# A change to a kernel

A Trainium2 kernel in Tile. Each change is traced through the code before it is run; then its result is given, and at the end why.

## The inputs

From the reference program:

~~~python
D_MODEL = 1024
BATCH = 1
SEQ = 1024
DEPTH = 1
CHUNK = 64
MIX_W = D_MODEL
FOX_W = MIX_W // 2
LRU_W = MIX_W - FOX_W
FOX_HEADS = 8
FOX_HD = FOX_W // FOX_HEADS
LRU_BLOCKS = 8
LRU_BW = LRU_W // LRU_BLOCKS
LRU_C = 8.0
CONV_K = 4
D_FF = 4 * D_MODEL
Q_BLOCK = 128
LN_EPS = 1e-5
DN_ALPHA = (2.0 * DEPTH) ** 0.25
DN_BETA = (8.0 * DEPTH) ** -0.25
Q_OFF = 0
K_OFF = Q_OFF + FOX_W
V_OFF = K_OFF + FOX_W
LX_OFF = V_OFF + FOX_W
LG_OFF = LX_OFF + LRU_W
FG_OFF = LG_OFF + LRU_W
IN_COLS = FG_OFF + FOX_HEADS
kernel_name = "fox_rglru_macaron_deepnorm_block"
_drawn_inputs = setup_inputs
def setup_inputs(seed: int = 0) -> dict:
    key = jax.random.key(seed)
    ks = iter(jax.random.split(key, 32))
    f32 = jnp.float32
    def nrm(shape, scale):
        return jax.random.normal(next(ks), shape, f32) * scale
    d_in, d_ff = D_MODEL ** -0.5, D_FF ** -0.5
    x = jax.random.normal(next(ks), (BATCH, SEQ, D_MODEL), f32)
    w_in = nrm((DEPTH, D_MODEL, IN_COLS), d_in)
    w_in = w_in.at[:, :, V_OFF:V_OFF + FOX_W].multiply(DN_BETA)
    a0 = jax.random.uniform(next(ks), (DEPTH, LRU_W), f32, 0.9, 0.999)
    p = a0 ** (1.0 / LRU_C)
    lru_lambda = jnp.log(p) - jnp.log1p(-p)
    return {
        "x": x,
        "ffn1_w_gate": nrm((DEPTH, D_MODEL, D_FF), d_in),
        "ffn1_w_up": nrm((DEPTH, D_MODEL, D_FF), d_in),
        "ffn1_w_down": nrm((DEPTH, D_FF, D_MODEL), d_ff * DN_BETA),
        "ln1_g": 1.0 + nrm((DEPTH, D_MODEL), 0.02),
        "ln1_b": nrm((DEPTH, D_MODEL), 0.02),
        "w_in": w_in,
        "b_forget": 3.0 + nrm((DEPTH, FOX_HEADS), 0.1),
        "conv_w": nrm((DEPTH, CONV_K, LRU_W), CONV_K ** -0.5),
        "conv_b": nrm((DEPTH, LRU_W), 0.02),
        "rg_wa": nrm((DEPTH, LRU_BLOCKS, LRU_BW, LRU_BW), LRU_BW ** -0.5),
        "rg_ba": nrm((DEPTH, LRU_BLOCKS, LRU_BW), 0.02),
        "rg_wx": nrm((DEPTH, LRU_BLOCKS, LRU_BW, LRU_BW), LRU_BW ** -0.5),
        "rg_bx": nrm((DEPTH, LRU_BLOCKS, LRU_BW), 0.02),
        "lru_lambda": lru_lambda,
        "w_out": nrm((DEPTH, MIX_W, D_MODEL), (MIX_W ** -0.5) * DN_BETA),
        "ln2_g": 1.0 + nrm((DEPTH, D_MODEL), 0.02),
        "ln2_b": nrm((DEPTH, D_MODEL), 0.02),
        "ffn2_w_gate": nrm((DEPTH, D_MODEL, D_FF), d_in),
        "ffn2_w_up": nrm((DEPTH, D_MODEL, D_FF), d_in),
        "ffn2_w_down": nrm((DEPTH, D_FF, D_MODEL), d_ff * DN_BETA),
        "ln3_g": 1.0 + nrm((DEPTH, D_MODEL), 0.02),
        "ln3_b": nrm((DEPTH, D_MODEL), 0.02),
    }
def setup_inputs(seed=0):
    import zlib
    import numpy as np
    out = dict(_drawn_inputs(seed))
    spreads = {}
    factors = {'ln1_g': 2.671,
     'b_forget': 64.0,
     'rg_ba': 30.05,
     'rg_bx': 28.697,
     'ln2_g': 2.831,
     'ln2_b': 2.847,
     'ln3_g': 7.538,
     'ln3_b': 7.769}
    for name, (base, spread) in spreads.items():
        noise = np.random.default_rng([zlib.crc32(name.encode()), seed]).standard_normal(out[name].shape)
        drawn = base * np.exp(spread * noise) if base else spread * noise
        out[name] = __import__('jax').numpy.asarray(drawn.astype(out[name].dtype))
    for name, factor in factors.items():
        out[name] = (out[name] * factor).astype(out[name].dtype)
    return out
~~~

## The kernel

This version passes the check below. Parts that the changes do not touch are left out, as marked.

~~~python
import math
from contextlib import ExitStack, contextmanager
import concourse.bass as bass
import concourse.tile as tile
from concourse import mybir
from concourse._compat import with_exitstack
from concourse.masks import make_identity
F32 = mybir.dt.float32
F32R = mybir.dt.float32r
I32 = mybir.dt.int32
AF = mybir.ActivationFunctionType
ALU = mybir.AluOpType
PSUM = bass.MemoryType.PSUM
DRAM = bass.MemoryType.DRAM
P = 128
D = 1024
T = 1024
FF = 4096
KT = D // P
NT = T // P
H = 512
FOX = 512
HEADS = 8
Q_OFF, K_OFF, V_OFF, LX_OFF, LG_OFF, FG_OFF = 0, 512, 1024, 1536, 2048, 2560
ALPHA = 2.0 ** 0.25
EPS = 1e-5
VW = 256 + 2 * HEADS
GELU_C = math.sqrt(2.0 / math.pi)
def f32(ap):
    return ap.bitcast(F32)
class Block:
    def __init__(self, ctx, tc):
        self.tc, self.nc, self.ctx = tc, tc.nc, ctx
        self.n = 0
        self.A = {}
        def pool(name, bufs=1, **kw):
            return ctx.enter_context(tc.tile_pool(name=name, bufs=bufs, **kw))
        self.const = pool("const")
        self.rawp = pool("rawp", 2)
        self.rowp = pool("rowp", NT)
        self.small = pool("small", 4)
        self.dram = pool("scr", 1, space=DRAM)
        nc = self.nc
        self.ident = self.const.tile([P, P], F32, name="ident")
        make_identity(nc, self.ident)
        self.eps = self.const.tile([P, 1], F32, name="eps")
        nc.vector.memset(self.eps, EPS)
    @contextmanager
    def pool(self, name, bufs=1, **kw):
        with self.tc.tile_pool(name=self.nm(name), bufs=bufs, reuse_waits="tile", **kw) as p:
            yield p
    @contextmanager
    def banks(self):
        with self.pool("bank", 8, space=PSUM) as ps:
            yield lambda: ps.tile([P, H], F32, tag="b", name=self.nm("b"))
    def row(self):
        return self.rowp.tile([P, D], F32, tag="row", name=self.nm("row"))
    def rows(self):
        r = {i: self.row() for j in range(4) for i in (j, j + 4)}
        return [r[i] for i in range(NT)]
    def open_acc(self, src):
        self.acc = self.rows()
        for i in range(NT):
            self.nc.gpsimd.dma_start(self.acc[i], src[i * P:(i + 1) * P, :])
            self.scale_acc(i)
    def scale_acc(self, i):
        self.nc.gpsimd.tensor_scalar(self.acc[i], self.acc[i], ALPHA, 1.0, op0=ALU.mult, op1=ALU.mult)
    @contextmanager
    def psum(self):
        with self.pool("psS", 2, space=PSUM) as self.psS, self.pool("psA", 4, space=PSUM) as self.psA:
            yield
    def nm(self, s):
        self.n += 1
        return f"{s}_{self.n}"
    def s_tile(self):
        return self.psS.tile([P, 2, H], F32, tag="s", name=self.nm("s"))
    def s_banks(self):
        s = self.s_tile()
        return iter([s[:, 0, :], s[:, 1, :]]).__next__
    def a_tile(self):
        return self.psA.tile([P, H], F32, tag="a", name=self.nm("a"))
    def raw(self, shape):
        return self.rawp.tile(shape, F32, tag="raw", name=self.nm("raw"))
    def split(self, src, shape, pool, tag):
        nc = self.nc
        hi = pool.tile(shape, F32R, tag=tag, name=self.nm("hi"))
        lo = pool.tile(shape, F32R, tag=tag, name=self.nm("lo"))
        nc.scalar.copy(hi, src)
        nc.vector.tensor_tensor(lo, src, f32(hi), ALU.subtract)
        return hi, lo
    def split_ws(self, src, k):
        hi, lo = (self.wsp.tile([P, 4 * VW], F32R, tag="ws", name=self.nm("w"))[:, 0:D].rearrange("p (k c) -> p k c", k=k) for _ in range(2))
        self.nc.scalar.copy(hi, src)
        self.nc.vector.tensor_tensor(lo, src, f32(hi), ALU.subtract)
        return hi, lo
    def mm3(self, out, lhs, rhs, first, last):
        mm = self.nc.tensor.matmul
        (ah, al), (bh, bl) = lhs, rhs
        mm(out, ah, bh, start=first, stop=False)
        mm(out, ah, bl, start=False, stop=False)
        mm(out, al, bh, start=False, stop=last)
    def open_xT(self, pool):
        self.xT = [
            tuple(pool.tile([P, KT, H], F32R, name=self.nm(f"xT{half}{part}")) for part in "hl")
            for half in range(2)
        ]
# ... lines 107 to 115 left out
        for pt, k0, k1 in groups:
# ... lines 117 to 122 left out
    def load_gb(self, g, b):
        gb = self.raw([P, 2, D])
        for j, v in enumerate((g, b)):
            self.nc.sync.dma_start(gb[:, j, :], bass.AP(tensor=v.tensor, offset=v.offset, ap=[[0, P], [1, D]]))
        self.nc.gpsimd.tensor_scalar(gb[:, 0, :], gb[:, 0, :], -1.0, 1.0, op0=ALU.mult, op1=ALU.mult)
        return gb
    def layer_norm(self, i, gb):
        nc, v = self.nc, self.nc.vector
        a = self.acc[i]
        st = self.small.tile([P, 2, 6], F32, tag="st", name=self.nm("st"))
        for j in range(2):
            v.bn_stats(st[:, j, :], a[:, j * H:(j + 1) * H])
        s = self.small.tile([P, 8], F32, tag="ln", name=self.nm("ln"))
# ... lines 136 to 146 left out
        else:
            v.scalar_tensor_tensor(a, a, y, gb[:, 1, :], op0=ALU.mult, op1=ALU.add)
    def project(self, out, w, half, wsl=slice(0, P)):
        for k in range(KT):
            self.mm3(out, (w[0][:, k, wsl], w[1][:, k, wsl]), tuple(x[:, k, :] for x in self.xT[half]), k == 0, k == KT - 1)
    def down_tile(self, i, f_tiles, scale, halves=(0, 1)):
        ts = slice(i * P, (i + 1) * P)
        for d in halves:
            ds = slice(d * H, (d + 1) * H)
            pa = self.a_tile()
            for n, (h, w) in enumerate(f_tiles):
                self.mm3(pa, tuple(v[:, ts] for v in h), tuple(v[:, ds] for v in w), n == 0, n == len(f_tiles) - 1)
            self.nc.vector.scalar_tensor_tensor(self.acc[i][:, ds], pa, scale, self.acc[i][:, ds], op0=ALU.mult, op1=ALU.add)
    def down(self, f_tiles, scale, gb=None, after=None):
        for i in range(NT):
            self.down_tile(i, f_tiles, scale)
            if gb is not None:
                self.layer_norm(i, gb)
                if 2 <= i < 6:
                    after(i - 2)
        if gb is not None:
            for i in range(4, NT):
                after(i)
    def open_blocks(self, pool, names):
        for n in names:
            t = tuple(pool.tile([P, KT if n == "1" else 4, H], F32R, name=self.nm("A" + n)) for _ in range(2))
            if n == "1":
                self.A["11"] = tuple(v[:, 0:4, :] for v in t)
                self.A["12"] = tuple(v[:, 4:KT, :] for v in t)
            else:
                self.A[n] = t
    def transposed(self, rows, bank):
        out = []
        for g in range(2):
            pt = bank()
            for k in range(4):
                c = (4 * g + k) * P
                self.nc.tensor.transpose(pt[:, k * P:(k + 1) * P], rows[:, c:c + P], self.ident)
            out.append(pt.rearrange("p (k t) -> p k t", t=P))
        return out
    def block_parts(self, name, j, src, eng=None):
        hi, lo = (t[:, :, j * P:(j + 1) * P] for t in self.A[name])
        self.nc.scalar.copy(hi, src)
        (eng or self.nc.vector).tensor_tensor(lo, src, f32(hi), ALU.subtract)
    def blocks_1(self, j, rows, bank):
        a11, a12 = self.transposed(rows, bank)
        self.block_parts("11", j, a11)
        self.block_parts("12", j, a12)
    def blocks_2(self, j, rows1, rows2, bank, tp):
        nc, v = self.nc, self.nc.vector
        a11, a12 = self.transposed(rows1, bank)
        a21, a22 = self.transposed(rows2, bank)
        t21, t22, s1, s2 = (tp.tile([P, 4, P], F32, tag="t", name=self.nm("t")) for _ in range(4))
        nc.scalar.copy(t21, a21)
        v.tensor_tensor(s1, a22, t21, ALU.add)
        self.block_parts("s1", j, s1)
        v.tensor_tensor(s2, s1, a11, ALU.subtract)
        self.block_parts("s2", j, s2, nc.gpsimd)
        v.tensor_tensor(t22, a12, s2, ALU.subtract)
        self.block_parts("s4", j, t22, nc.gpsimd)
        v.tensor_tensor(t21, a11, t21, ALU.subtract)
        self.block_parts("s3", j, t21, nc.gpsimd)
        self.block_parts("22", j, a22)
    def gate_up(self, wg, wu, h_d, bank, tp, wsp, blocks_2, aside=None):
        nc, v = self.nc, self.nc.vector
        A = self.A
        views = [w.rearrange("(k p) f -> p k f", p=P) for w in (wg, wu)]
        def weights(pair, n, w):
            r = self.raw([P, KT, 2 * P])
            nc.sync.dma_start(r, views[n][:, :, pair * 2 * P:(pair + 1) * 2 * P])
            b11, b12 = r[:, 0:4, 0:P], r[:, 0:4, P:]
            b21, b22 = r[:, 4:KT, 0:P], r[:, 4:KT, P:]
            def parts(src):
                return self.split(src, [P, 4, P], wsp, "ws")
            def less(x, y):
                t = tp.tile([P, 4, P], F32, tag="t", name=self.nm("t"))
                v.tensor_tensor(t, x, y, ALU.subtract)
                return t
            w["11"] = parts(b11)
            if pair == 0:
                w["21"] = parts(b21)
                yield
            t1 = less(b12, b11)
            w["t1"] = parts(t1)
            t2 = less(b22, t1)
            w["t2"] = parts(t2)
            w["22"] = parts(b22)
            w["t3"] = parts(less(b22, b12))
            if pair:
                w["21"] = parts(b21)
            w["t4"] = parts(less(b21, t2))
            yield
        def product(out, w, a):
            for k in range(4):
                self.mm3(out, tuple(t[:, k, :] for t in w), tuple(t[:, k, :] for t in a), k == 0, k == 3)
        def halves(n):
            t = [self.row() for _ in range((n + 1) // 2)]
            return [t[k // 2][:, k % 2 * H:(k % 2 + 1) * H] for k in range(n)]
        class Matrix:
            def __init__(m, w, c):
                m.w, m.c = w, c
                m.p1, m.p5 = halves(2)
            def copy(m, out, n, a):
                x = bank()
                product(x, m.w[n], A[a])
                nc.scalar.copy(out, x)
            def plus(m, out, n, a, y):
                x = bank()
                product(x, m.w[n], A[a])
                v.tensor_tensor(out, x, y, ALU.add)
            def first(m):
                m.copy(m.p1, "11", "11")
            def second(m):
                m.plus(m.c[0], "21", "12", m.p1)
            def others(m):
                (u,), (c11, c12, c21, c22) = halves(1), m.c
                m.copy(m.p5, "t1", "s1")
                m.plus(u, "t2", "s2", m.p1)
                v.tensor_tensor(c12, u, m.p5, ALU.add)
                m.plus(c12, "22", "s4", c12)
                m.plus(u, "t3", "s3", u)
                v.tensor_tensor(c22, u, m.p5, ALU.add)
                yield
                m.plus(c21, "t4", "22", u)
        def silu(g):
            for t in g:
                nc.scalar.activation(t, t, AF.Silu)
        NP = FF // P // 2
        for pair in range(NP):
            wgu = [{}, {}]
            steps = [weights(pair, n, w) for n, w in enumerate(wgu)]
            for x in steps:
                next(x)
            gate = Matrix(wgu[0], None)
            gate.c = g = halves(4)
            if pair:
                h = [self.row() for _ in range(2)]
                up = Matrix(wgu[1], None)
            else:
                up = Matrix(wgu[1], None)
                h = [self.row() for _ in range(2)]
            up.c = [h[n][:, m * H:(m + 1) * H] for m in range(2) for n in range(2)]
            if pair == 0:
                for k, step in enumerate((gate.first, gate.second, up.first, up.second)):
                    step()
                    blocks_2(k)
                for x in steps:
                    next(x)
                for m in (gate, up):
                    list(m.others())
                    if m is gate:
                        silu(g)
            else:
                for m in (gate, up):
                    m.first()
                    for _ in m.others():
                        m.second()
                    if m is gate:
                        silu(g)
            for x, y in zip(up.c, g):
# ... lines 307 to 312 left out
    def down_ffn(self, wd, h_d, ln, after):
# ... lines 314 to 316 left out
        NF = FF // P
        chunks = [[2 * c, 2 * c + 1] for c in range(NF // 2 - 2)] + [list(range(NF - 4, NF))]
        with self.pool("dn_raw", 2) as rp, self.pool("dn_w", 8) as wp, self.pool("dn_h", 10) as hp:
            for chunk in chunks:
                tiles = []
                for f0 in chunk[::2]:
                    pairs = []
                    for src, pool in ((h_v, hp), (wd_v, wp)):
                        own = pool is hp or chunk is chunks[-1]
                        r = rp.tile([P, 2, D], F32, tag="r", name=self.nm("r")) if own else self.raw([P, 2, D])
                        nc.sync.dma_start(r, src[:, f0:f0 + 2, :])
                        pairs.append([self.split(r[:, j, :], [P, D], pool, "p") for j in range(2)])
                    tiles += list(zip(*pairs))
# ... lines 330 to 333 left out
    def log1p_exp_neg_abs(self, pool, x, shape):
        nc = self.nc
        e, z, z2, s = (pool.tile(shape, F32, name=self.nm("lp")) for _ in range(4))
        nc.scalar.activation(e, x, AF.Abs)
        nc.scalar.activation(e, e, AF.Exp, scale=-1.0)
# ... lines 339 to 348 left out
    def mixer_consts(self, conv_w, conv_b, wa, ba, wx, bx, lam, b_forget, w_in):
        nc, c = self.nc, self.const
        self.cw = c.tile([P, 4, 4], F32, name="cw")
        for k in range(4):
            nc.gpsimd.dma_start(self.cw[:, :, k], conv_w[k].rearrange("(c p) -> p c", p=P))
        vecs = []
        for nme, v in (("cb", conv_b), ("hba", ba.rearrange("b j -> (b j)")), ("hbx", bx.rearrange("b j -> (b j)")), ("lam", lam)):
            t = c.tile([P, 4], F32, name=nme)
            nc.gpsimd.dma_start(t, v.rearrange("(c p) -> p c", p=P))
            vecs.append(t)
        self.cb, self.hba, self.hbx, lam_t = vecs
        for t in (self.hba, self.hbx):
            nc.vector.tensor_scalar(t, t, 0.5, None, op0=ALU.mult)
        self.sp2 = c.tile([P, 4], F32, name="sp2")
        self.spm4 = c.tile([P, 4], F32, name="spm4")
        l1p = self.log1p_exp_neg_abs(c, lam_t, [P, 4])
        nc.vector.tensor_scalar(lam_t, lam_t, -1.0, 0.0, op0=ALU.mult, op1=ALU.max)
        nc.vector.tensor_tensor(l1p, l1p, lam_t, ALU.add)
        nc.vector.tensor_scalar(self.sp2, l1p, 2.0, None, op0=ALU.mult)
        nc.vector.tensor_scalar(self.spm4, l1p, -4.0, None, op0=ALU.mult)
        self.gate_src = [w.rearrange("(c two) i j -> two c i j", two=2) for w in (wa, wx)]
        self.gate_raw = c.tile([P, 2, P], F32, name="gate_raw")
        nc.gpsimd.memset(self.gate_raw, 0.0)
        self.bf = c.tile([P, HEADS], F32, name="bf")
        nc.gpsimd.dma_start(self.bf, bass.AP(tensor=b_forget.tensor, offset=b_forget.offset, ap=[[0, P], [1, HEADS]]))
        wr = c.tile([P, KT, HEADS], F32, name="wfr")
        nc.gpsimd.dma_start(wr, w_in.rearrange("(k p) f -> p k f", p=P)[:, :, FG_OFF:FG_OFF + HEADS])
        self.fgz = c.tile([P, NT, HEADS], F32, name="fgz")
        self.wf = wr
        self.tri = c.tile([P, P], F32, name="tri")
        self.ones = c.tile([P, P], F32, name="ones")
        nc.gpsimd.memset(self.ones, 1.0)
        nc.gpsimd.affine_select(self.tri, self.ones, pattern=[[1, P]], compare_op=ALU.is_ge, fill=0.0, base=0, channel_multiplier=-1)
    def gate_w(self, c, tp):
        raw = self.gate_raw
        for n, src in enumerate(self.gate_src):
            for b in range(2):
                self.nc.gpsimd.dma_start(raw[b * 64:(b + 1) * 64, n, b * 64:(b + 1) * 64], src[b, c])
        return self.split(raw, [P, 2, P], tp, "gw")
    def lru(self, c, half, s, tp, mix, state):
        nc, v = self.nc, self.nc.vector
        def tmp(tag, shape=(P, H), dt=F32):
            return tp.tile(list(shape), dt, tag=tag, name=self.nm(tag))
        zx = tp.tile([P, H + 3], F32, tag="zx", name=self.nm("zx"))
        if half == 0:
            v.memset(zx[:, 0:3], 0.0)
        else:
            v.tensor_copy(zx[:, 0:3], state["z"])
        nc.scalar.copy(zx[:, 3:], s[:, 0, :])
        if half == 0:
            state["z"] = self.small.tile([P, 3], F32, tag="zc", name=self.nm("zc"))
            v.tensor_copy(state["z"], zx[:, H:H + 3])
        g = tmp("g")
        nc.scalar.activation(g, s[:, 1, :], AF.Square)
        nc.gpsimd.tensor_scalar(g, g, 0.044715, 1.0, op0=ALU.mult, op1=ALU.add)
        v.tensor_tensor(g, g, s[:, 1, :], ALU.mult)
        nc.scalar.activation(g, g, AF.Tanh, scale=GELU_C)
        v.scalar_tensor_tensor(g, g, 1.0, s[:, 1, :], op0=ALU.add, op1=ALU.mult)
        u = tmp("u")
        v.tensor_scalar(u, zx[:, 3:], self.cw[:, c, 3:4], self.cb[:, c:c + 1], op0=ALU.mult, op1=ALU.add)
        for k in (2, 1, 0):
            v.scalar_tensor_tensor(u, zx[:, k:k + H], self.cw[:, c, k:k + 1], u, op0=ALU.mult, op1=ALU.add)
        uh, ul = tmp("ua", dt=F32R), tmp("ue", dt=F32R)
        nc.scalar.copy(uh, u)
        v.tensor_tensor(ul, u, f32(uh), ALU.subtract)
        gates = []
        for n in range(2):
            pa = self.a_tile()
            self.mm3(pa, tuple(w[:, n, :] for w in state["w"]), (uh, ul), True, True)
            gates.append(pa)
        t, tg, a, e = tmp("t"), tmp("tg"), tmp("ua"), tmp("ue")
        nc.scalar.activation(t, gates[0], AF.Tanh, bias=self.hba[:, c:c + 1], scale=0.5)
        nc.scalar.activation(tg, gates[1], AF.Tanh, bias=self.hbx[:, c:c + 1], scale=0.5)
        nc.scalar.activation(a, t, AF.Exp, bias=self.spm4[:, c:c + 1], scale=self.spm4[:, c:c + 1])
        nc.scalar.activation(t, t, AF.Tanh, bias=self.sp2[:, c:c + 1], scale=self.sp2[:, c:c + 1])
        v.tensor_scalar(a, a, 0.5, 0.5, op0=ALU.mult, op1=ALU.add)
        v.scalar_tensor_tensor(e, t, 1.0, a, op0=ALU.add, op1=ALU.mult)
        v.scalar_tensor_tensor(e, e, 2.0, a, op0=ALU.subtract, op1=ALU.mult)
        v.scalar_tensor_tensor(a, t, 1.0, e, op0=ALU.subtract, op1=ALU.mult)
        v.scalar_tensor_tensor(tg, tg, 1.0, u, op0=ALU.add, op1=ALU.mult)
        v.tensor_tensor(tg, tg, e, ALU.mult)
        nc.scalar.activation(t, t, AF.Sqrt)
        v.tensor_tensor(tg, tg, t, ALU.mult)
        v.tensor_tensor_scan(e, a, tg, 0.0 if half == 0 else state["h"], ALU.mult, ALU.add)
        if half == 0:
            state["h"] = self.small.tile([P, 1], F32, tag="hc", name=self.nm("hc"))
            v.tensor_copy(state["h"], e[:, H - 1:H])
        v.scalar_tensor_tensor(g, g, -0.5, e, op0=ALU.mult, op1=ALU.mult)
        hs = slice(half * H, (half + 1) * H)
        nc.scalar.copy(mix[0][:, hs], g)
        v.tensor_tensor(mix[1][:, hs], g, f32(mix[0][:, hs]), ALU.subtract)
    def forget(self):
        nc, v, c, z = self.nc, self.nc.vector, self.const, self.fgz
        l1p = self.log1p_exp_neg_abs(c, z, [P, NT, HEADS])
        v.scalar_tensor_tensor(z, z, 0.0, l1p, op0=ALU.min, op1=ALU.subtract)
        pre = l1p
        v.memset(pre[:, 0, :], 0.0)
        for i in range(1, NT):
            v.tensor_tensor(pre[:, i, :], pre[:, i - 1, :], z[:, i - 1, :], ALU.add)
        pc = self.a_tile()
        nc.tensor.matmul(pc[:, 0:64], self.tri, z.rearrange("p i h -> p (i h)"), start=True, stop=False)
        nc.tensor.matmul(pc[:, 0:64], self.ones, pre.rearrange("p i h -> p (i h)"), start=False, stop=True)
        v.tensor_copy(z.rearrange("p i h -> p (i h)"), pc[:, 0:64])
        pt = self.a_tile()
        nc.tensor.transpose(pt[0:64, 0:P], z.rearrange("p i h -> p (i h)"), self.ident)
        ct = c.tile([64, P], F32, name="ct")
        v.tensor_copy(ct, pt[0:64, 0:P])
        self.cum_d = self.dram.tile([HEADS, T], F32, name="cum_d")
        for i in range(NT):
            nc.gpsimd.dma_start(self.cum_d[:, i * P:(i + 1) * P], ct[i * HEADS:(i + 1) * HEADS, :])
    def mixer_in(self, w_in):
        nc = self.nc
        wv = w_in.rearrange("(k p) f -> p k f", p=P)
        self.q_d, self.k_d = (self.dram.tile([HEADS, 2, 64, T], F32, name=f"{n}_d") for n in "qk")
        self.v_d = self.dram.tile([HEADS, T, P], F32, name="v_d")
        self.mix_lru = []
        def load(off):
            r = self.raw([P, KT, 2 * P])
            nc.sync.dma_start(r, wv[:, :, off:off + 2 * P])
            return r
        def parts(r, j):
            return self.split_ws(r[:, :, j * P:(j + 1) * P], KT)
        with self.tc.tile_pool(name="lru_t", bufs=1, reuse_waits="tile") as tp, \
                self.tc.tile_pool(name="lru_g", bufs=4, reuse_waits="tile") as gp, \
                self.tc.tile_pool(name="ev", bufs=3, reuse_waits="tile") as ev:
            def lru_half(j, half):
                s = self.s_tile()
                self.project(s[:, 0, :], lw[j][0], half)
                self.project(s[:, 1, :], lw[j][1], half)
                self.lru(2 * cc + j, half, s, tp, mixes[j], states[j])
            def qk_half(j, half):
                s = self.s_tile()
                hs = slice(half * H, (half + 1) * H)
                for n, (w, scale, dst) in enumerate(zip(qw[j], (-0.125, 1.0), (self.q_d, self.k_d))):
                    self.project(s[:, n, :], w, half)
                    hl = [ev.tile([P, H], F32R, tag="ev", name=self.nm("ev")) for _ in range(2)]
                    nc.scalar.activation(hl[0], s[:, n, :], AF.Copy, scale=scale)
                    nc.vector.scalar_tensor_tensor(hl[1], s[:, n, :], scale, f32(hl[0]), op0=ALU.mult, op1=ALU.subtract)
                    h0 = 2 * (2 * cc + j)
                    for l in range(2):
                        nc.sync.dma_start(dst[h0:h0 + 2, l, :, hs], f32(hl[l]))
            def v_tile(i):
                pa = self.a_tile()
                ts = slice((i % 4) * P, (i % 4 + 1) * P)
                xh, xl = (x[:, :, ts] for x in self.xT[i // 4])
                width = VW if cc == 0 else 256
                for k in range(KT):
                    wh, wl = (w[:, k % 4, :] for w in vw[k // 4])
                    nc.tensor.matmul(pa[:, 0:width], xh[:, k, :], wh[:, 0:width], start=k == 0, stop=False)
                    nc.tensor.matmul(pa[:, 0:256], xh[:, k, :], wl[:, 0:256], start=False, stop=False)
                    nc.tensor.matmul(pa[:, 0:width], xl[:, k, :], wh[:, 0:width], start=False, stop=k == KT - 1)
                if cc == 0:
                    z = self.fgz[:, i, :]
                    nc.vector.tensor_tensor(z, pa[:, 256:256 + HEADS], self.bf, ALU.add)
                    nc.vector.tensor_tensor(z, z, pa[:, 256 + HEADS:VW], ALU.add)
                hl = ev.tile([P, 4, 2, 64], F32R, tag="ev", name=self.nm("evv"))
                pv = pa[:, 0:256].rearrange("p (h d) -> p h d", h=4)
                for par in range(2):
                    hi, lo = hl[:, par::2, par, :], hl[:, par::2, 1 - par, :]
                    nc.scalar.copy(hi, pv[:, par::2, :])
                    nc.vector.tensor_tensor(lo, pv[:, par::2, :], f32(hi), ALU.subtract)
                nc.sync.dma_start(self.v_d[4 * cc:4 * cc + 4, i * P:(i + 1) * P].rearrange("h t d -> t h d"),
                                  f32(hl.rearrange("p h l d -> p h (l d)")))
            for cc in range(2):
                lraw = [load(LX_OFF + cc * 256), load(LG_OFF + cc * 256)]
                mixes = [tuple(self.hp.tile([P, T], F32R, tag="h", name=self.nm("mix")) for _ in range(2)) for _ in range(2)]
                states = [{"w": self.gate_w(2 * cc + j, gp)} for j in range(2)]
                lw = [[parts(r, j) for r in lraw] for j in range(2)]
                for half in range(2):
                    lru_half(0, half)
                    lru_half(1, half)
                qraw = [load(Q_OFF + cc * 256), load(K_OFF + cc * 256)]
                qw = []
                for j in range(2):
                    qw.append([parts(r, j) for r in qraw])
                    for half in range(2):
                        qk_half(j, half)
                r = load(V_OFF + cc * 256)
                vw = []
                for g in range(2):
                    ks = slice(4 * g, 4 * g + 4)
                    hi, lo = (self.wsp.tile([P, 4, VW], F32R, tag="ws", name=self.nm("wv")) for _ in range(2))
# ... lines 531 to 541 left out
                self.mix_lru += mixes
    def out_w(self, w_out, row0):
        w = []
        wv = w_out.rearrange("(f p) d -> p f d", p=P)
        for c in range(2):
            r = self.raw([P, 2, D])
            f0 = row0 // P + 2 * c
            self.nc.sync.dma_start(r, wv[:, f0:f0 + 2, :])
            for j in range(2):
                w.append(tuple(t[:, 0, :] for t in self.split_ws(r[:, j:j + 1, :], 1)))
        return w
    def attention(self, w_out, mixp):
# ... lines 554 to 557 left out
        with self.pool("att_p", 3) as pp, self.pool("att_t", 1) as tp, self.pool("att_pt", 6) as ptp, self.pool("att_qk", 2) as qkp:
            def load(h):
                q, kh, kl = (qkp.tile([P, T], F32R, tag=t, name=self.nm(t)) for t in ("q", "kh", "kl"))
                vt = qkp.tile([P, NT, P], F32R, tag="v", name=self.nm("v"))
                cum = qkp.tile([P, T], F32, tag="cum", name=self.nm("cum"))
                nc.sync.dma_start(f32(q), self.q_d[h].rearrange("l d t -> (l d) t"))
                for j in range(2):
                    rows = slice(64 * j, 64 * j + 64)
                    nc.sync.dma_start(f32(kh[rows]), self.k_d[h, 0])
                    nc.sync.dma_start(f32(kl[rows]), self.k_d[h, 1])
                nc.sync.dma_start(f32(vt), self.v_d[h].rearrange("(j p) d -> p j d", p=P))
                row = self.cum_d[h:h + 1, :]
                nc.sync.dma_start(cum, bass.AP(tensor=row.tensor, offset=row.offset, ap=[[0, P], [1, T]]))
                return q, kh, kl, vt, cum
            def probs(h, i):
# ... lines 573 to 582 left out
                p = pp.tile([P, T], F32, tag="p", name=self.nm("p"))
                nc.gpsimd.affine_select(cum[:, ts], cum[:, ts], pattern=[[-1, P]], compare_op=ALU.is_ge, fill=1e30, base=0, channel_multiplier=1)
                m = self.small.tile([P, 4], F32, tag="m", name=self.nm("m"))
# ... lines 586 to 590 left out
            def to_pT(h, i, p):
                if i % 2:
                    pts[h, i // 2] = [tuple(ptp.tile([P, 4, 256], F32R, tag="pt", name=self.nm("pt")) for _ in range(2))
# ... lines 594 to 604 left out
            def values(h, qt):
# ... lines 606 to 618 left out
                if b:
# ... lines 620 to 622 left out
                    if qt == 0 and h < HEADS - 1:
                        for l in range(2):
                            nc.sync.dma_start(mix_d[h // 2][l], f32(mixes[h // 2][l]))
            heads, pts, ps, outs, mixes = {}, {}, {}, {}, {}
            mix_d = [self.dram.tile([2, P, T], F32, name=f"mix{c}_d") for c in range(3)]
            units = [(h, i) for h in range(HEADS) for i in reversed(range(NT))]
            fill = [(i, d) for i in range(NT) for d in range(2)]
            AHEAD = 2
            heads[0] = load(0)
            for n in range(len(units) + AHEAD + 1):
                if n < len(units):
# ... lines 634 to 636 left out
                    if i == NT - 1:
                        if h % 2 == 0:
                            outs[h // 2] = tp.tile([P, T], F32, tag="o", name=self.nm("o"))
                        else:
                            mixes[h // 2] = tuple(mixp.tile([P, T], F32R, tag="h", name=self.nm("mix")) for _ in range(2))
# ... lines 642 to 651 left out
            for c in range(3):
                self.mix_fox.append(tuple(self.hp.tile([P, T], F32R, tag="h", name=self.nm("mix")) for _ in range(2)))
# ... lines 654 to 664 left out
):
    nc = tc.nc
    blk = Block(ctx, tc)
    xf = x[0]
    h_d = [blk.dram.tile([FF // P, P, T], F32, name=f"h{n}_d") for n in range(2)]
    x2_d = blk.dram.tile([T, D], F32, name="x2_d")
    REST = ("s1", "s2", "s4", "s3")
    with blk.pool("xr", side="right") as xr, blk.pool("gu_ws", 16, side="right") as wsp, \
# ... lines 673 to 675 left out
        rows = blk.rows()
# ... lines 677 to 683 left out
        blk.gate_up(ffn1_w_gate[0], ffn1_w_up[0], h_d[0], bank, tp, wsp, lambda j: blk.blocks_2(j, rows[j], rows[j + 4], bank, tp), lambda: blk.mixer_consts(
# ... lines 685 to 698 left out
        wsp = right.enter_context(blk.pool("gu_ws", 16, side="right"))
# ... lines 700 to 702 left out
        def normed(i):
            nc.gpsimd.dma_start(x2_d[i * P:(i + 1) * P, :], blk.acc[i])
            if i < 4:
                blk.blocks_1(i, blk.acc[i], blk.s_banks())
        blk.down(list(zip(blk.mix_fox, w_fox)), 1.0, gb, normed)
        left.close()
    with blk.pool("xl") as xl, blk.pool("gu_t", 4) as tp, blk.banks() as bank:
        blk.open_blocks(xl, REST)
        blk.gate_up(ffn2_w_gate[0], ffn2_w_up[0], h_d[1], bank, tp, wsp, lambda j: blk.blocks_2(j, blk.acc[j], blk.acc[j + 4], bank, tp))
# ... lines 712 to 716 left out
_INS = ['x', 'ffn1_w_gate', 'ffn1_w_up', 'ffn1_w_down', 'ln1_g', 'ln1_b', 'w_in', 'b_forget', 'conv_w', 'conv_b',
        'rg_wa', 'rg_ba', 'rg_wx', 'rg_bx', 'lru_lambda', 'w_out', 'ln2_g', 'ln2_b',
        'ffn2_w_gate', 'ffn2_w_up', 'ffn2_w_down', 'ln3_g', 'ln3_b']
_OUTS = [((1, T, D), 'float32')]
def kernel(**inputs):
# ... lines 722 to 728 left out
    for name in _INS:
        a = _np.ascontiguousarray(inputs[name])
        arrays[f"in_{name}_dram"] = a
        args.append(nc.dram_tensor(f"in_{name}_dram", a.shape, _mybir.dt.from_np(a.dtype), kind="ExternalInput").ap())
    for i, (shape, dtype) in enumerate(_OUTS):
        dt = _mybir.dt.from_np(_np.dtype(dtype))
        args.append(nc.dram_tensor(f"out_{i}_dram", shape, dt, kind="ExternalOutput").ap())
# ... lines 736 to 740 left out
~~~

## The check

Each version is built for the chip and then run in the instruction-level simulator with its race detector on. The run must end, and the outputs must be finite and agree with the reference within bounds. A version can fail by a data race, a semaphore race, a deadlock, NaN or inf, wrong values, a read of memory that it has not written, or a refusal by the build. The simulator fills memory that was never written with NaN and refuses most reads of bytes that still belong to an earlier tile. Tile gives a tile its slot at its first write; tiles of one tag take their slots in the order in which the code first writes them, while other ready work may be reordered; a deadlock over slots is found when the kernel is built.

## Change 1, to the kernel above

~~~diff
--- before.py
+++ after.py
@@ -56,7 +56,7 @@
     def row(self):
         return self.rowp.tile([P, D], F32, tag="row", name=self.nm("row"))
     def rows(self):
-        r = {i: self.row() for j in range(4) for i in (j, j + 4)}
+        r = {i: self.row() for i in (4, 5, 6, 7, 0, 1, 2, 3)}
         return [r[i] for i in range(NT)]
     def open_acc(self, src):
         self.acc = self.rows()
@@ -175,49 +175,57 @@
                 self.A["12"] = tuple(v[:, 4:KT, :] for v in t)
             else:
                 self.A[n] = t
-    def transposed(self, rows, bank):
-        out = []
-        for g in range(2):
-            pt = bank()
-            for k in range(4):
-                c = (4 * g + k) * P
-                self.nc.tensor.transpose(pt[:, k * P:(k + 1) * P], rows[:, c:c + P], self.ident)
-            out.append(pt.rearrange("p (k t) -> p k t", t=P))
-        return out
+    def transposed(self, rows, half, bank):
+        pt = bank()
+        for k in range(4):
+            c = (4 * half + k) * P
+            self.nc.tensor.transpose(pt[:, k * P:(k + 1) * P], rows[:, c:c + P], self.ident)
+        return pt.rearrange("p (k t) -> p k t", t=P)
     def block_parts(self, name, j, src, eng=None):
         hi, lo = (t[:, :, j * P:(j + 1) * P] for t in self.A[name])
         self.nc.scalar.copy(hi, src)
         (eng or self.nc.vector).tensor_tensor(lo, src, f32(hi), ALU.subtract)
     def blocks_1(self, j, rows, bank):
-        a11, a12 = self.transposed(rows, bank)
-        self.block_parts("11", j, a11)
-        self.block_parts("12", j, a12)
-    def blocks_2(self, j, rows1, rows2, bank, tp):
+        for half, name in enumerate(("11", "12")):
+            self.block_parts(name, j, self.transposed(rows, half, bank))
+    def blocks_2(self, rows, bank, tmp):
         nc, v = self.nc, self.nc.vector
-        a11, a12 = self.transposed(rows1, bank)
-        a21, a22 = self.transposed(rows2, bank)
-        t21, t22, s1, s2 = (tp.tile([P, 4, P], F32, tag="t", name=self.nm("t")) for _ in range(4))
-        nc.scalar.copy(t21, a21)
-        v.tensor_tensor(s1, a22, t21, ALU.add)
-        self.block_parts("s1", j, s1)
-        v.tensor_tensor(s2, s1, a11, ALU.subtract)
-        self.block_parts("s2", j, s2, nc.gpsimd)
-        v.tensor_tensor(t22, a12, s2, ALU.subtract)
-        self.block_parts("s4", j, t22, nc.gpsimd)
-        v.tensor_tensor(t21, a11, t21, ALU.subtract)
-        self.block_parts("s3", j, t21, nc.gpsimd)
-        self.block_parts("22", j, a22)
-    def gate_up(self, wg, wu, h_d, bank, tp, wsp, blocks_2, aside=None):
+        r1, r2 = rows[0:4], rows[4:NT]
+        t21, s = [], []
+        for j in range(4):
+            t21.append(tmp())
+            s.append(tmp())
+            nc.scalar.copy(t21[j], self.transposed(r2[j], 0, bank))
+            a22 = self.transposed(r2[j], 1, bank)
+            v.tensor_tensor(s[j], a22, t21[j], ALU.add)
+            self.block_parts("s1", j, s[j])
+            self.block_parts("22", j, a22)
+        yield
+        for j in range(4):
+            a11, a12 = (self.transposed(r1[j], half, bank) for half in range(2))
+            v.tensor_tensor(s[j], s[j], a11, ALU.subtract)
+            self.block_parts("s2", j, s[j])
+            v.tensor_tensor(t21[j], a11, t21[j], ALU.subtract)
+            self.block_parts("s3", j, t21[j], nc.gpsimd)
+            v.tensor_tensor(s[j], a12, s[j], ALU.subtract)
+            self.block_parts("s4", j, s[j], nc.gpsimd)
+            yield
+    def gate_up(self, wg, wu, h_d, rows, bank, tp, wsp, aside=None):
         nc, v = self.nc, self.nc.vector
         A = self.A
         views = [w.rearrange("(k p) f -> p k f", p=P) for w in (wg, wu)]
+        def block(dt=F32):
+            return wsp.tile([P, 4, P], dt, tag="ws", name=self.nm("ws"))
         def weights(pair, n, w):
             r = self.raw([P, KT, 2 * P])
             nc.sync.dma_start(r, views[n][:, :, pair * 2 * P:(pair + 1) * 2 * P])
             b11, b12 = r[:, 0:4, 0:P], r[:, 0:4, P:]
             b21, b22 = r[:, 4:KT, 0:P], r[:, 4:KT, P:]
             def parts(src):
-                return self.split(src, [P, 4, P], wsp, "ws")
+                hi, lo = block(F32R), block(F32R)
+                nc.scalar.copy(hi, src)
+                v.tensor_tensor(lo, src, f32(hi), ALU.subtract)
+                return hi, lo
             def less(x, y):
                 t = tp.tile([P, 4, P], F32, tag="t", name=self.nm("t"))
                 v.tensor_tensor(t, x, y, ALU.subtract)
@@ -225,85 +233,105 @@
             w["11"] = parts(b11)
             if pair == 0:
                 w["21"] = parts(b21)
-                yield
+            yield
             t1 = less(b12, b11)
             w["t1"] = parts(t1)
-            t2 = less(b22, t1)
-            w["t2"] = parts(t2)
+            if pair == 0:
+                t2 = less(b22, t1)
+                w["t4"] = parts(less(b21, t2))
+                yield
+                w["t2"] = parts(t2)
+            else:
+                t2 = less(b22, t1)
+                w["t2"] = parts(t2)
+            yield
             w["22"] = parts(b22)
+            yield
             w["t3"] = parts(less(b22, b12))
+            yield
             if pair:
                 w["21"] = parts(b21)
-            w["t4"] = parts(less(b21, t2))
-            yield
-        def product(out, w, a):
-            for k in range(4):
-                self.mm3(out, tuple(t[:, k, :] for t in w), tuple(t[:, k, :] for t in a), k == 0, k == 3)
+                w["t4"] = parts(less(b21, t2))
         def halves(n):
             t = [self.row() for _ in range((n + 1) // 2)]
             return [t[k // 2][:, k % 2 * H:(k % 2 + 1) * H] for k in range(n)]
         class Matrix:
-            def __init__(m, w, c):
-                m.w, m.c = w, c
+            def __init__(m):
+                m.w = {}
                 m.p1, m.p5 = halves(2)
-            def copy(m, out, n, a):
+            def product(m, n, a):
                 x = bank()
-                product(x, m.w[n], A[a])
-                nc.scalar.copy(out, x)
-            def plus(m, out, n, a, y):
-                x = bank()
-                product(x, m.w[n], A[a])
-                v.tensor_tensor(out, x, y, ALU.add)
-            def first(m):
-                m.copy(m.p1, "11", "11")
-            def second(m):
-                m.plus(m.c[0], "21", "12", m.p1)
-            def others(m):
-                (u,), (c11, c12, c21, c22) = halves(1), m.c
-                m.copy(m.p5, "t1", "s1")
-                m.plus(u, "t2", "s2", m.p1)
-                v.tensor_tensor(c12, u, m.p5, ALU.add)
-                m.plus(c12, "22", "s4", c12)
-                m.plus(u, "t3", "s3", u)
-                v.tensor_tensor(c22, u, m.p5, ALU.add)
-                yield
-                m.plus(c21, "t4", "22", u)
+                for k in range(4):
+                    self.mm3(x, tuple(t[:, k, :] for t in m.w[n]), tuple(t[:, k, :] for t in A[a]), k == 0, k == 3)
+                return x
+            def one(m):
+                nc.scalar.copy(m.p1, m.product("11", "11"))
+            def two(m):
+                v.tensor_tensor(m.c[0], m.product("21", "12"), m.p1, ALU.add)
+            def five(m):
+                nc.scalar.copy(m.p5, m.product("t1", "s1"))
+            def six(m):
+                v.tensor_tensor(m.u, m.product("t2", "s2"), m.p1, ALU.add)
+                v.tensor_tensor(m.c[1], m.u, m.p5, ALU.add)
+            def three(m):
+                v.tensor_tensor(m.c[1], m.product("22", "s4"), m.c[1], ALU.add)
+            def seven(m):
+                v.tensor_tensor(m.u, m.product("t3", "s3"), m.u, ALU.add)
+                v.tensor_tensor(m.c[3], m.u, m.p5, ALU.add)
+            def four(m):
+                v.tensor_tensor(m.c[2], m.product("t4", "22"), m.u, ALU.add)
+            def four_alone(m):
+                nc.scalar.copy(m.c[2], m.product("t4", "22"))
+            def seven_four(m):
+                m.seven()
+                v.tensor_tensor(m.c[2], m.c[2], m.u, ALU.add)
         def silu(g):
             for t in g:
                 nc.scalar.activation(t, t, AF.Silu)
-        NP = FF // P // 2
-        for pair in range(NP):
-            wgu = [{}, {}]
-            steps = [weights(pair, n, w) for n, w in enumerate(wgu)]
-            for x in steps:
-                next(x)
-            gate = Matrix(wgu[0], None)
-            gate.c = g = halves(4)
-            if pair:
-                h = [self.row() for _ in range(2)]
-                up = Matrix(wgu[1], None)
+        for pair in range(FF // P // 2):
+            if pair == 0:
+                gate, up = Matrix(), Matrix()
+                g0, h0, g1, h1, u = (self.row() for _ in range(5))
+                us = u[:, 0:H], u[:, H:]
             else:
-                up = Matrix(wgu[1], None)
-                h = [self.row() for _ in range(2)]
+                gate = Matrix()
+                g0, g1 = (self.row() for _ in range(2))
+                (ug,) = halves(1)
+                h0, h1 = (self.row() for _ in range(2))
+                up = Matrix()
+                us = ug, halves(1)[0]
+            h = h0, h1
+            gate.u, up.u = us
+            gate.c = [g[:, k * H:(k + 1) * H] for g in (g0, g1) for k in range(2)]
             up.c = [h[n][:, m * H:(m + 1) * H] for m in range(2) for n in range(2)]
+            w = [weights(pair, n, m.w) for n, m in enumerate((gate, up))]
             if pair == 0:
-                for k, step in enumerate((gate.first, gate.second, up.first, up.second)):
-                    step()
-                    blocks_2(k)
-                for x in steps:
+                blocks = self.blocks_2(rows, bank, block)
+                for x in w:
                     next(x)
+                gate.one()
+                next(blocks)
+                gate.two()
+                up.one()
+                for x in w:
+                    next(x)
+                up.two()
+                for step in ("five", "four_alone", "six", "three", "seven_four"):
+                    for m in (gate, up):
+                        getattr(m, step)()
+                        next(blocks, None)
+                    for x in w:
+                        next(x, None)
+                silu(gate.c)
+            else:
+                for x in w:
+                    list(x)
                 for m in (gate, up):
-                    list(m.others())
+                    for step in ("one", "five", "six", "three", "seven", "two", "four"):
+                        getattr(m, step)()
                     if m is gate:
-                        silu(g)
-            else:
-                for m in (gate, up):
-                    m.first()
-                    for _ in m.others():
-                        m.second()
-                    if m is gate:
-                        silu(g)
-            for x, y in zip(up.c, g):
+                        silu(gate.c)
+            for x, y in zip(up.c, gate.c):
                 v.tensor_tensor(x, x, y, ALU.mult)
             for n in range(2):
                 store = nc.gpsimd.dma_start(h_d[2 * pair + n], h[n])
@@ -323,7 +351,7 @@
                     pairs = []
                     for src, pool in ((h_v, hp), (wd_v, wp)):
                         own = pool is hp or chunk is chunks[-1]
-                        r = rp.tile([P, 2, D], F32, tag="r", name=self.nm("r")) if own else self.raw([P, 2, D])
+                        r = rp.tile([P, 8 * VW], F32, tag="r", name=self.nm("r"))[:, 0:2 * D].rearrange("p (f d) -> p f d", f=2) if own else self.raw([P, 2, D])
                         nc.sync.dma_start(r, src[:, f0:f0 + 2, :])
                         pairs.append([self.split(r[:, j, :], [P, D], pool, "p") for j in range(2)])
                     tiles += list(zip(*pairs))
@@ -462,31 +490,29 @@
         self.q_d, self.k_d = (self.dram.tile([HEADS, 2, 64, T], F32, name=f"{n}_d") for n in "qk")
         self.v_d = self.dram.tile([HEADS, T, P], F32, name="v_d")
         self.mix_lru = []
-        def load(off):
-            r = self.raw([P, KT, 2 * P])
-            nc.sync.dma_start(r, wv[:, :, off:off + 2 * P])
-            return r
-        def parts(r, j):
-            return self.split_ws(r[:, :, j * P:(j + 1) * P], KT)
+        def columns(*offs):
+            r = self.raw([P, 2, KT, P])
+            for n, off in enumerate(offs):
+                nc.sync.dma_start(r[:, n], wv[:, :, off:off + P])
+            return [self.split_ws(r[:, n], KT) for n in range(2)]
         with self.tc.tile_pool(name="lru_t", bufs=1, reuse_waits="tile") as tp, \
                 self.tc.tile_pool(name="lru_g", bufs=4, reuse_waits="tile") as gp, \
                 self.tc.tile_pool(name="ev", bufs=3, reuse_waits="tile") as ev:
-            def lru_half(j, half):
+            def lru_half(c, half):
                 s = self.s_tile()
-                self.project(s[:, 0, :], lw[j][0], half)
-                self.project(s[:, 1, :], lw[j][1], half)
-                self.lru(2 * cc + j, half, s, tp, mixes[j], states[j])
-            def qk_half(j, half):
+                self.project(s[:, 0, :], lw[0], half)
+                self.project(s[:, 1, :], lw[1], half)
+                self.lru(c, half, s, tp, mix, state)
+            def qk_half(c, half):
                 s = self.s_tile()
                 hs = slice(half * H, (half + 1) * H)
-                for n, (w, scale, dst) in enumerate(zip(qw[j], (-0.125, 1.0), (self.q_d, self.k_d))):
+                for n, (w, scale, dst) in enumerate(zip(qw, (-0.125, 1.0), (self.q_d, self.k_d))):
                     self.project(s[:, n, :], w, half)
                     hl = [ev.tile([P, H], F32R, tag="ev", name=self.nm("ev")) for _ in range(2)]
                     nc.scalar.activation(hl[0], s[:, n, :], AF.Copy, scale=scale)
                     nc.vector.scalar_tensor_tensor(hl[1], s[:, n, :], scale, f32(hl[0]), op0=ALU.mult, op1=ALU.subtract)
-                    h0 = 2 * (2 * cc + j)
                     for l in range(2):
-                        nc.sync.dma_start(dst[h0:h0 + 2, l, :, hs], f32(hl[l]))
+                        nc.gpsimd.dma_start(dst[2 * c:2 * c + 2, l, :, hs], f32(hl[l]))
             def v_tile(i):
                 pa = self.a_tile()
                 ts = slice((i % 4) * P, (i % 4 + 1) * P)
@@ -507,23 +533,23 @@
                     hi, lo = hl[:, par::2, par, :], hl[:, par::2, 1 - par, :]
                     nc.scalar.copy(hi, pv[:, par::2, :])
                     nc.vector.tensor_tensor(lo, pv[:, par::2, :], f32(hi), ALU.subtract)
-                nc.sync.dma_start(self.v_d[4 * cc:4 * cc + 4, i * P:(i + 1) * P].rearrange("h t d -> t h d"),
+                nc.gpsimd.dma_start(self.v_d[4 * cc:4 * cc + 4, i * P:(i + 1) * P].rearrange("h t d -> t h d"),
                                   f32(hl.rearrange("p h l d -> p h (l d)")))
-            for cc in range(2):
-                lraw = [load(LX_OFF + cc * 256), load(LG_OFF + cc * 256)]
-                mixes = [tuple(self.hp.tile([P, T], F32R, tag="h", name=self.nm("mix")) for _ in range(2)) for _ in range(2)]
-                states = [{"w": self.gate_w(2 * cc + j, gp)} for j in range(2)]
-                lw = [[parts(r, j) for r in lraw] for j in range(2)]
+            for c in range(4):
+                mix = tuple(self.hp.tile([P, T], F32R, tag="h", name=self.nm("mix")) for _ in range(2))
+                self.mix_lru.append(mix)
+                state = {"w": self.gate_w(c, gp)}
+                lw = columns(LX_OFF + c * P, LG_OFF + c * P)
+                qw = None
                 for half in range(2):
-                    lru_half(0, half)
-                    lru_half(1, half)
-                qraw = [load(Q_OFF + cc * 256), load(K_OFF + cc * 256)]
-                qw = []
-                for j in range(2):
-                    qw.append([parts(r, j) for r in qraw])
-                    for half in range(2):
-                        qk_half(j, half)
-                r = load(V_OFF + cc * 256)
+                    lru_half(c, half)
+                    qw = qw or columns(Q_OFF + c * P, K_OFF + c * P)
+                    qk_half(c, half)
+                if c % 2 == 0:
+                    continue
+                cc = c // 2
+                r = self.raw([P, KT, 2 * P])
+                nc.sync.dma_start(r, wv[:, :, V_OFF + cc * 256:V_OFF + (cc + 1) * 256])
                 vw = []
                 for g in range(2):
                     ks = slice(4 * g, 4 * g + 4)
@@ -539,7 +565,6 @@
                     v_tile(i)
                 if cc == 0:
                     self.forget()
-                self.mix_lru += mixes
     def out_w(self, w_out, row0):
         w = []
         wv = w_out.rearrange("(f p) d -> p f d", p=P)
@@ -622,12 +647,12 @@
                     v.tensor_tensor(lo, t[:, cols], f32(hi), ALU.subtract)
                     if qt == 0 and h < HEADS - 1:
                         for l in range(2):
-                            nc.sync.dma_start(mix_d[h // 2][l], f32(mixes[h // 2][l]))
+                            nc.gpsimd.dma_start(mix_d[h // 2][l], f32(mixes[h // 2][l]))
             heads, pts, ps, outs, mixes = {}, {}, {}, {}, {}
             mix_d = [self.dram.tile([2, P, T], F32, name=f"mix{c}_d") for c in range(3)]
             units = [(h, i) for h in range(HEADS) for i in reversed(range(NT))]
             fill = [(i, d) for i in range(NT) for d in range(2)]
-            AHEAD = 2
+            AHEAD = 3
             heads[0] = load(0)
             for n in range(len(units) + AHEAD + 1):
                 if n < len(units):
@@ -681,7 +706,7 @@
                 nc.gpsimd.dma_start(rows[i], xf[i * P:(i + 1) * P, :])
         for j in range(4):
             blk.blocks_1(j, rows[j], bank)
-        blk.gate_up(ffn1_w_gate[0], ffn1_w_up[0], h_d[0], bank, tp, wsp, lambda j: blk.blocks_2(j, rows[j], rows[j + 4], bank, tp), lambda: blk.mixer_consts(
+        blk.gate_up(ffn1_w_gate[0], ffn1_w_up[0], h_d[0], rows, bank, tp, wsp, lambda: blk.mixer_consts(
             conv_w[0], conv_b[0], rg_wa[0], rg_ba[0], rg_wx[0], rg_bx[0], lru_lambda[0], b_forget[0], w_in[0]))
     with blk.psum():
         blk.open_acc(xf)
@@ -708,7 +733,7 @@
         left.close()
     with blk.pool("xl") as xl, blk.pool("gu_t", 4) as tp, blk.banks() as bank:
         blk.open_blocks(xl, REST)
-        blk.gate_up(ffn2_w_gate[0], ffn2_w_up[0], h_d[1], bank, tp, wsp, lambda j: blk.blocks_2(j, blk.acc[j], blk.acc[j + 4], bank, tp))
+        blk.gate_up(ffn2_w_gate[0], ffn2_w_up[0], h_d[1], blk.acc, bank, tp, wsp)
     right.close()
     with blk.psum():
         blk.open_acc(x2_d)
~~~

### Trace

1. The hunks, in order.
 - `rows()`: tile() order becomes 4..7, 0..3 (tag "row", 8 slots).
 - `transposed`: returns one half per call, one bank each; `blocks_1` follows.
 - `blocks_2`: a generator. Temporaries `t21[j]`, `s[j]` come from tag "ws" (16 slots) instead of "t".
 - `gate_up`: takes `rows`; `weights` has new yields and, in pair 0, a new order; `Matrix` is split into named steps; row tiles are regrouped.
 - `down_ffn`: the `rp` tile goes from 2048 to 8*272 = 2176 floats.
 - `mixer_in`: one loop over four c; `columns`; stores of q, k, v move to `nc.gpsimd`.
 - `attention`: the mix_d store moves to gpsimd; AHEAD goes from 2 to 3.
 - Two call sites.

2. `rows()`. Slots go by first write, not by the tile() call. `open_acc` still writes `self.acc[i]` for i = 0..7, and the list returned is still indexed by i. The loads for the first FFN are partly left out; they are indexed as `rows[i]`, so contents do not move.

3. `transposed` in `normed`. `blk.s_banks()` hands out exactly two halves, `s[:, 0, :]` and `s[:, 1, :]`. `blocks_1` calls `transposed` for half 0 and half 1, so `bank()` is called twice. Columns are (4*half+k)*128: 0..511 into "11", 512..1023 into "12", as before.

4. `blocks_2` values. Phase 1: t21 = a21, s = a22 + a21, parts "s1" and "22". Phase 2: s = s - a11 ("s2"), t21 = a11 - t21 ("s3"), s = a12 - s ("s4"). The old code has s2 = s1 - a11, s3 = a11 - a21, s4 = a12 - s2. They are equal. Each overwrite of `s[j]` follows the `block_parts` that reads it, and Tile orders that write after read. The gpsimd operands are `s[j]`, `t21[j]` and A, all SBUF; "22" has a PSUM source and uses the default vector engine. The Trainium skill's PSUM page bars GpSimd from PSUM and lets VectorE take one PSUM input; each tensor_tensor here has one at most.

5. Does a product read a block before it exists in pair 0? Calls to `next(blocks)`: the first after `gate.one()` writes s1 and 22 for j = 0..3. Then "five" gate, "five" up, "four_alone" gate and "four_alone" up give j = 0, 1, 2, 3. "five" reads s1; "four_alone" reads 22; "six", "three", "seven_four" read s2, s4, s3, all complete by then. Later calls return None.

6. Weights in pair 0. The first next gives 11 and 21. The second, before `up.two()`, gives t1 and t4. After "five" comes t2; after "four_alone", 22; after "six", t3. "six" needs t2, "three" needs 22, "seven_four" needs t3: each key is present when `m.w[n]` is looked up. In later pairs `list(x)` makes all seven first.

7. Arithmetic of the products. c0 = p1 + w21·A12. u = p1 + t2·s2; c1 = u + p5 + w22·s4. u += t3·s3; c3 = u + p5. c2 = t4·A22, then c2 += u in `seven_four`. These are the old sums. `gate.c` lists g0 left, g0 right, g1 left, g1 right; `up.c` is h0 left, h1 left, h0 right, h1 right. Both match the old layout, and `silu(gate.c)` still precedes the multiplication.

8. "ws" slots in pair 0. First writes: gate 11, 21 (4), up 11, 21 (4), then t21 and s for four j (8): 16, exactly full. Next, gate t1 needs gate 11, freed by `gate.one`; gate t4 needs gate 21, freed by `gate.two`; up t1 needs up 11, freed by `up.one`; up t4 needs up 21, freed by `up.two`, which comes later in the code. Could that close a cycle? `up.two` on TensorE needs only its weights, A12 and a bank; none of these waits for up t4. After "five" four slots of t1 serve t2; after "four_alone" four of t4 serve 22; after "six" four of t2 serve t3. No wait points back.

9. "t" slots, with 4 in the second FFN. Gate t1, t2, d4 and up t1' fill four. t1 frees after `parts(t1)` and t2; d4 frees after its parts; up t2' and d4' take those. t2 and t2' stay until their parts. The first FFN's count is left out, but the old `blocks_2` drew t21, t22, s1 and s2 from that tag. In later pairs t1, t2, the t3 difference and d4 fit four.

10. "row" slots. In pair 0 the eight input rows hold all slots. New rows by first write: gate p1/p5, g0, up p1/p5, h0, g1, u, h1. `gate.one` copies into a row before any is free, so does it hang? Rows 4..7 are released by the phase-1 transposes, which need banks and A buffers but not p1; one bank holds gate.one's result, leaving seven. Those four slots serve gate p, g0, up p, h0. g1 first appears in "four_alone", after j = 0 and j = 1 are transposed; u and h1 appear in "six", after j = 3. The last pair-0 row is the seventh of eight.

11. A middle pair, 7. First writes: gate p, ug, g0, g1, up p, uu, h1, h0: eight. Each takes a slot from pair 6, whose work needs nothing of pair 7. "ws" has 14 for gate then 14 for up; the products consume 11, t1, t2, 22, t3, 21, t4 in the order written, so slots free in that order. Pair 15 is the same. The removed `NP` is not used in a printed line; the loop's tail is partly left out.

12. `down_ffn` tile and space. Columns 0:2048 of 2176 rearrange to [P, 2, 1024]; the DMA fills all that `r[:, j, :]` reads. Growth is 2 × 512 = 1024 bytes. If the four xT tiles (65536) are open beside it: raw 16384, row 32768, dn_raw 17408, dn_w 32768, dn_h 40960, const about 5056, small about 768. The sum is 211648, under the skill's limit of about 208 KiB. Which pools are open is partly left out, so the total is only an estimate, and it leaves about 1,200 bytes.

13. `mixer_in`. `columns` writes both `r[:, n]`, each [P, 8, 128], and `split_ws` reads the same. Offsets LX_OFF + c*128 equal the old cc*256 + j*128. lw takes 4 slots and qw 4 at once: eight, the same as the old lw for two j. `qw = qw or columns(...)` loads once per c, at half 0. Heads 2c and 2c+1 equal the old h0. `mix_lru` receives c = 0..3 in order. `state` carries z and h from half 0 to half 1 of one c, and is renewed for the next. cc = c // 2 is set before `v_tile`, after c = 1 and c = 3.

14. Stores on gpsimd. Sources are `f32(...)` and destinations F32, so no cast. The loads of q_d, k_d and v_d on sync follow through Tile's dependency on the DRAM tiles, as they do for `cum_d`, written by gpsimd and read by sync. Queue order is not relied on. The v store has 512 runs of 512 bytes, few for the ring.

15. AHEAD = 3 with "att_p" of 3. The loop's stages are partly left out. If `to_pT` runs at n - AHEAD, p_n is written in code before p_(n-3) is read for the last time, so four are wanted. Is it a cycle? p_n waits for `to_pT(n-3)`, which reads only p_(n-3); probs(n+1) comes later in code and cannot take its slot first. Step 10's `gate.one` shows the same shape of a release later in the code. `outs` and `mixes` are keyed by h // 2, so the extra lag does not mix heads. This costs a stall at most, on the printed lines.

16. Weighing: values, keys and slot orders agree everywhere printed. The riskiest new access is `gate.one` plus the eight temporaries, which fill "ws" exactly; `up.two()`, which needs no further "ws" slot, closes it. The residual risk is the unseen attention schedule and the thin space margin. The forecast is that the version will pass.

Verdict before the run: it passes the check (chance of passing: 82 in 100).

### Result

The version passed the check.

## Why change 1 passed

A near version deadlocked:

~~~text
DeadlockException: Deadlock detected!
Tile row_34_178 (needed by I-217, InstTensorCopy from kernel.py::268) is waiting for a slot of tag 'row' of pool 'rowp' (bufs=8); all of that tag's slots are held by row_18_106, row_19_107, row_20_108, row_21_109, row_22_110, row_23_111, row_24_112, row_25_113.
Tile b_100_480 (needed by I-481, InstMatmult from kernel.py::182) is waiting for a slot of tag 'b' of pool 'bank_5' (bufs=8); all of that tag's slots are held by b_50_204, b_67_282, b_68_296, b_75_322, b_87_381, b_89_396, b_98_450, b_99_465.
[cut]
~~~

From that version to this one (the hunks that bear on the fault; 3 others are left out):

~~~diff
--- before.py
+++ after.py
@@ -197,22 +197,18 @@
             s.append(tmp())
             nc.scalar.copy(t21[j], self.transposed(r2[j], 0, bank))
-            v.tensor_tensor(s[j], self.transposed(r2[j], 1, bank), t21[j], ALU.add)
+            a22 = self.transposed(r2[j], 1, bank)
+            v.tensor_tensor(s[j], a22, t21[j], ALU.add)
             self.block_parts("s1", j, s[j])
+            self.block_parts("22", j, a22)
         yield
         for j in range(4):
-            v.tensor_tensor(s[j], s[j], self.transposed(r1[j], 0, bank), ALU.subtract)
-            self.block_parts("s2", j, s[j], nc.gpsimd)
-        yield
-        for j in range(4):
-            v.tensor_tensor(s[j], self.transposed(r1[j], 1, bank), s[j], ALU.subtract)
+            a11, a12 = (self.transposed(r1[j], half, bank) for half in range(2))
+            v.tensor_tensor(s[j], s[j], a11, ALU.subtract)
+            self.block_parts("s2", j, s[j])
+            v.tensor_tensor(t21[j], a11, t21[j], ALU.subtract)
+            self.block_parts("s3", j, t21[j], nc.gpsimd)
+            v.tensor_tensor(s[j], a12, s[j], ALU.subtract)
             self.block_parts("s4", j, s[j], nc.gpsimd)
-        yield
-        for j in range(4):
-            v.tensor_tensor(t21[j], self.transposed(r1[j], 0, bank), t21[j], ALU.subtract)
-            self.block_parts("s3", j, t21[j], nc.gpsimd)
-        yield
-        for j in range(4):
-            self.block_parts("22", j, self.transposed(r2[j], 1, bank))
-        yield
+            yield
     def gate_up(self, wg, wu, h_d, rows, bank, tp, wsp, aside=None):
         nc, v = self.nc, self.nc.vector
@@ -270,5 +270,4 @@
                 v.tensor_tensor(m.c[0], m.product("21", "12"), m.p1, ALU.add)
             def five(m):
-                (m.u,) = halves(1)
                 nc.scalar.copy(m.p5, m.product("t1", "s1"))
             def six(m):
@@ -282,16 +281,27 @@
             def four(m):
                 v.tensor_tensor(m.c[2], m.product("t4", "22"), m.u, ALU.add)
+            def four_alone(m):
+                nc.scalar.copy(m.c[2], m.product("t4", "22"))
+            def seven_four(m):
+                m.seven()
+                v.tensor_tensor(m.c[2], m.c[2], m.u, ALU.add)
         def silu(g):
             for t in g:
                 nc.scalar.activation(t, t, AF.Silu)
         for pair in range(FF // P // 2):
-            gate = Matrix()
-            gate.c = halves(4)
             if pair == 0:
+                gate, up = Matrix(), Matrix()
+                g0, h0, g1, h1, u = (self.row() for _ in range(5))
+                us = u[:, 0:H], u[:, H:]
+            else:
+                gate = Matrix()
+                g0, g1 = (self.row() for _ in range(2))
+                (ug,) = halves(1)
+                h0, h1 = (self.row() for _ in range(2))
                 up = Matrix()
-                h = [self.row() for _ in range(2)]
-            else:
-                h = [self.row() for _ in range(2)]
-                up = Matrix()
+                us = ug, halves(1)[0]
+            h = h0, h1
+            gate.u, up.u = us
+            gate.c = [g[:, k * H:(k + 1) * H] for g in (g0, g1) for k in range(2)]
             up.c = [h[n][:, m * H:(m + 1) * H] for m in range(2) for n in range(2)]
             w = [weights(pair, n, m.w) for n, m in enumerate((gate, up))]
@@ -307,11 +317,10 @@
                     next(x)
                 up.two()
-                for step in ("five", "six", "three", "seven", "four"):
-                    if step != "four":
-                        next(blocks)
-                        for x in w:
-                            next(x)
+                for step in ("five", "four_alone", "six", "three", "seven_four"):
                     for m in (gate, up):
                         getattr(m, step)()
+                        next(blocks, None)
+                    for x in w:
+                        next(x, None)
                 silu(gate.c)
             else:
~~~

The tightest place is the start of pair 0: the eight input rows hold all eight "row" slots, and `nc.scalar.copy(m.p1, m.product("11", "11"))` needs one. The copy can run only after some input row's last read.

Here phase 1 of `blocks_2` makes both reads of `r2[j]`, with `self.block_parts("22", j, a22)` using the same transpose. Rows 4 to 7 are therefore free while only `gate.one` holds a bank. They serve gate `p1`, `g0`, up `p1` and `h0`; g1, u and h1 come as phase 2 frees rows 0 to 3.

The near version read `r1` three times and transposed `r2` again for "22" in its last phase. The first row release lay in its "s3" phase, called before "three". By then the code had issued eight products: one, two, five and six, for gate and up. Counting `nm` calls from b_50 gives the message's holders, if its `weights` (in a left-out hunk) made t1, t2 and 22 one per step: 50, 67, 68, 75, 87, 89, 98, 99. b_100, wanted by the transpose, is the first of "s3". Each evacuation depends on a row, each row on that transpose: a cycle. The rule comes from the message (a tag's slots all held) and from the code's order.

On a chip. No chip run of this version is shown, and a pass in the simulator leaves that open.

The trace in hindsight. Step 10 decided it: it found the full "row" tag at `gate.one`, and closed it with "Rows 4..7 are released by the phase-1 transposes", with seven banks left. 

Step 16, though, ranked the exact fill of "ws" as the riskiest access; the near version's message names "row" and "b" instead.

Recounted: 16 "ws" slots, seven "row" tiles in pair 0, eight in pair 7, 211648 bytes on step 12's assumed set, 512 runs for the v store.

Steps 2, 9, 12 and 15 leaned partly on left-out lines or an estimate. The pass settles the space doubt and the AHEAD = 3 doubt as far as build and simulator go; the stall that step 15 allows was not measured.

To carry over. When a generator that reads tiles is interleaved with work that needs their slots, find each tile's last read in code order and count the PSUM banks held by results that cannot be evacuated before it. Eight such products in eight banks close the cycle; one does not.
